# A change to a kernel

A Trainium2 kernel in raw Bass for eight cores. Each change is traced through the code before it is run; then its result is given, and at the end why.

## The inputs

From the reference program:

~~~python
D_MODEL = 1024
BATCH = 8
SEQ = 2048
DEPTH = 1
DEC_BATCH = 128
DEC_SEQ = 8
PAST_LEN = 16384
MIX_WIDTH = D_MODEL
RET_WIDTH = MIX_WIDTH // 2
RET_HEADS = 4
RET_HD = RET_WIDTH // RET_HEADS
CONV_WIDTH = MIX_WIDTH - RET_WIDTH
CONV_K = 3
RET_CHUNK = 128
ROPE_BASE = 10000.0
D_FF = ((8 * D_MODEL + 3 * 256 - 1) // (3 * 256)) * 256
IN_COLS = 4 * RET_WIDTH + 3 * CONV_WIDTH
NORM_EPS = 1e-6
GN_EPS = 1e-5
def setup_inputs(seed: int = 0) -> dict:
    key = jax.random.key(seed)
    ks = jax.random.split(key, 16)
    f32 = jnp.float32
    nrm = lambda k, s, sc: jax.random.normal(k, s, f32) * sc
    return {
        "x_prompt": nrm(ks[0], (BATCH, SEQ, D_MODEL), 1.0),
        "x_sample": nrm(ks[1], (DEC_BATCH, DEC_SEQ, D_MODEL), 1.0),
        "state_conv": nrm(ks[2], (DEPTH, DEC_BATCH, CONV_K - 1, CONV_WIDTH), 1.0),
        "state_ret": nrm(ks[3], (DEPTH, DEC_BATCH, RET_HEADS, RET_HD, RET_HD), 0.5),
        "norm1_g": 1.0 + nrm(ks[4], (DEPTH, D_MODEL), 0.01),
        "w_in": nrm(ks[5], (DEPTH, D_MODEL, IN_COLS), D_MODEL ** -0.5),
        "conv_w": nrm(ks[6], (DEPTH, CONV_K, CONV_WIDTH), 0.5),
        "ret_gn_g": 1.0 + nrm(ks[7], (DEPTH, RET_WIDTH), 0.01),
        "w_out": nrm(ks[8], (DEPTH, MIX_WIDTH, D_MODEL), MIX_WIDTH ** -0.5),
        "norm2_g": 1.0 + nrm(ks[9], (DEPTH, D_MODEL), 0.01),
        "w_gate": nrm(ks[10], (DEPTH, D_MODEL, D_FF), D_MODEL ** -0.5),
        "w_up": nrm(ks[11], (DEPTH, D_MODEL, D_FF), D_MODEL ** -0.5),
        "w_down": nrm(ks[12], (DEPTH, D_FF, D_MODEL), D_FF ** -0.5),
        "norm_f_g": 1.0 + nrm(ks[13], (D_MODEL,), 0.01),
    }
~~~

## The kernel

This version passes the check below. Parts that the changes do not touch are left out, as marked.

~~~python
import numpy as np
from contextlib import ExitStack
import concourse.bass as bass
import concourse.mybir as mybir
from concourse.bass_utils import run_bass_kernel_spmd
F32 = mybir.dt.float32
BF16 = mybir.dt.bfloat16
AF = mybir.ActivationFunctionType
ALU = mybir.AluOpType
D = 1024
SEQ = 2048
NCORES = 8
DEC_PER = 16
DEC_SEQ = 8
PAST_LEN = 16384
H = 4
HD = 128
CW = 512
DFF = 2816
NFC = 22
INC = 3584
NT = 17
SMP = 16
EPS = 1e-6
GN_EPS = 1e-5
NGU = 11
HB = DEC_PER // 2
HALF_POS = SEQ // 2
SOON = 4
LATER = 10
NFA = 8
NFB = NFC - NFA
MIX = [[0, 1, 2, 3], [4, 5, 6, 7], [8, 9, 10, 11], [12, 13, 14, 15], [SMP]]
FFN = [[0, 1, 2, 3], [4, 5, 6, 7], [8, 9, 10], [11, 12, 13], [14, 15, SMP]]
PASSES = FFN + FFN
CLOSING = FFN[-1][-1]
IN_FFN = "FDEUITA"
BQ, BK, BV, BG, BB, BC, BX = range(7)
CONV_BLK = (BC, BX, BB)
LOAD_ORDER = (BQ, BK, BV, BG, BC, BX, BB)
FIRST = ("K0 Y0 K0 X0 Y0 X0 K0 Y0 K0 P0 X0 P0 X0 P0 Y0 Q0 K0 P0 K0 X4 Q0 Y4 Q0*2 K0 P4 Q0 K0 Q0 Q4 Q0 Q4 Q0 R0.00 K0 Q0 "
         "R0.01 Q0 P1 R0.02 Q4 Q0*2 R0.03 R0.10 G4 Y1 X1 C0 Z4 G0 R0.11 P1 C0 G0 X1 G0*2 R0.12 R0.20 C0 R0.04 R0.13 C0*2 "
         "R0.14 P1 Y1 R0.21 C0 R0.22 R0.30 X1 C0 Y1 C0 R0.31 C0*3 R0.23 R0.32 R0.24 X1 C0 P1 R0.33 Y1 ")
MIDDLE = ("Qn Xm Qn {0} Qn {1} Pm {0} {2} Qn J4 Gn Rn.00 Gn Ym Rn.01 {2} Ym Gn {2} Xm Qn Bo Rn.02 Qn No Bo Rn.03 Bo Gn S4 "
# ... lines 45 to 47 left out
LAST = ("G3 Q3*2 G3 Q3 R3.00 Q3 A1 S4*2 L0 G3 Q3 A0 G3 R3.01 B2 S4 R3.02 Q3 B2 N2 R3.03 M2 B2*2 R3.10 N2 Q3 M2 R3.11 Q3 "
         "V4 Q3 R3.12 B2*2 H2 R3.04 H2 B2 N2 M2 R3.13 Q3 H2 R3.20 B2 Q3 R3.14 B4 N2 C3 L0 R3.21 Q3 C3*2 A2 M2 R3.22 L0 C3 "
         "R3.30 C3 B4 R3.23 L0 R3.31 C3 R3.24 C3 R3.32 N4 C3 H2 C3 R3.33 C3 R3.34 C3 M4 H4 C3 ")
DRAIN = ("F0 W0 F0*2 B3 V3 B3 F0 B3 F0 B3 F0 M3 N3 M3 F0 N3 F0 W0 H3 N3 B3 F0 A3 H3 B3 M3 F0 H3 F0*2 N3 B3*2 F0*3 H3 M3 F0 ")
FIRST_PASS = ("F1*4 A4 F1*2 I0*4 F1*2 L0 F1*8 L0 D0*8 T0*4 F2*2 L0 F2*4 I1*4 F2*6 L0 F2*4 D1*8 L0 T1*4 F3*6 I2*3 F3*4 L0 F3*6 "
# ... lines 53 to 78 left out
WORK = _work()
def qstep(g, k):
    if g == 4:
        return k, 0
    return (k // 4, k % 4) if g == 0 else (k % 3, k // 3)
def cstep(g, k):
    if g == 4:
        return None, k
    if g == 0:
        return k % 4, k // 4
    return k // 3, k % 3
def dstep(g, k):
    return (k % 4, k // 4) if g == 0 else (k // 2, k % 2)
def ffn_range(g):
    return (0, NFA) if g < 5 else (NFA, NFC)
def _count():
    bank, tp, so, oo, xo, no, ro, eo, fo, io = {}, {}, {}, {}, {}, {}, {}, {}, {}, {}
    def b(key):
        bank[key] = len(bank)
    for st, g, k in WORK:
        T = PASSES[g] if st in IN_FFN else MIX[g]
# ... lines 100 to 156 left out
BANK, TP, SO, OO, XO, NO, RO, EO, FO, IO = _count()
BY_F = sorted(FO, key=FO.get)
IO_A = [sum(k < len(T) for T in FFN) for k in range(4)]
BY_ON = sorted(OO, key=OO.get)
BY_X = sorted(XO, key=XO.get)
BY_N = sorted(NO, key=NO.get)
def _const_tables():
    half = HD // 2
# ... lines 165 to 170 left out
    for t in range(NT):
# ... lines 172 to 174 left out
        else:
            pos = (PAST_LEN + (p % DEC_SEQ)).astype(np.float32)
            power = (p % DEC_SEQ) + 1.0 - DEC_SEQ
        ang = (pos[:, None] * inv[None, :]).astype(np.float32).astype(np.float64)
        cs[:, t, 0, :] = np.cos(ang)
        cs[:, t, 1, :] = np.sin(ang)
        sig[:, t, :] = gam[None, :] ** (-power[:, None]) * (HD ** -0.5)
        geps[:, t, :] = GN_EPS * gam[None, :] ** (-2.0 * power[:, None])
    j = p[:, None]
    i = p[None, :]
    mask_p = (j <= i).astype(np.float32)
    mask_s = ((j <= i) & (j // DEC_SEQ == i // DEC_SEQ)).astype(np.float32)
    m1 = (p[:, None] // DEC_SEQ == np.arange(DEC_PER)[None, :]).astype(np.float32)
    return cs, sig, geps, mask_p, mask_s, m1, gam ** float(SEQ - HALF_POS), gam ** float(DEC_SEQ)
def build_program():
    _, _, _, _, _, _, g_end, g_smp = _const_tables()
    nc = bass.Bass("TRN2", target_bir_lowering=False)
    def din(name, shape, dt=F32):
        return nc.dram_tensor(name, list(shape), dt, kind="ExternalInput").ap()
    def dout(name, shape, dt=F32):
        return nc.dram_tensor(name, list(shape), dt, kind="ExternalOutput").ap()
    def dtmp(name, shape, dt):
        return nc.dram_tensor(name, list(shape), dt, kind="Internal").ap()
# ... lines 198 to 206 left out
    g2b_d = din("g2b", [128, D])
    gfb_d = din("gfb", [128, D])
    gngT_d = din("gngT", [128, 4])
    cwT_d = din("cwT", [128, 4, 3])
# ... lines 211 to 216 left out
    ident_d = din("ident", [128, 128])
    y_d = dout("y", [NT * 128, D])
    convp_d = dout("convp", [2, CW])
    retp_d = dout("retp", [H, HD, HD])
# ... lines 221 to 224 left out
    with ExitStack() as st:
        def sb(stack, name, shape, dt=F32):
            return stack.enter_context(nc.sbuf_tensor(name, [128] + list(shape), dt))
        def sem(name):
            return st.enter_context(nc.semaphore(name))
        xr = [sb(st, "xr%d" % i, [D]) for i in range(2)]
        junk = sb(st, "junk", [D], BF16)
        identf = sb(st, "identf", [128])
# ... lines 233 to 235 left out
        ms = sb(st, "ms", [3 * NT])
        rstd = sb(st, "rstd", [3 * NT])
        with ExitStack() as mix:
            order = (BG, BQ, BK, BV, BC, BX, BB)
# ... lines 240 to 268 left out
            ST = sb(mix, "ST", [H, 128], BF16)
# ... lines 270 to 279 left out
            gvar = sb(mix, "gvar", [H])
            grstd = sb(mix, "grstd", [H])
            gnmr = sb(mix, "gnmr", [H])
            m1c = sb(mix, "m1c", [DEC_PER])
            halo = sb(mix, "halo", [4, 2])
            convT = sb(mix, "convT", [4, 32])
            sc_tok = xTs
            convs_o = Ccps
            convp_o = u[:, 0:512].rearrange("p (c n) -> p c n", c=4)
            Tst = ra[0][:, :].rearrange("p (h v) -> p h v", h=H)
        ffn = st.enter_context(ExitStack())
        gu = [sb(ffn, "gu%d" % i, [8, 2, 256], BF16) for i in range(4)]
        wdnA = sb(ffn, "wdnA", [NFA, D], BF16)
        gu += [sb(ffn, "gu%d" % i, [8, 2, 256], BF16) for i in (4, 5, 6)]
        h2T = sb(ffn, "h2T", [NT, 8, 128], BF16)
        sgg = [sb(ffn, "sgg%d" % i, [512], BF16) for i in range(2)]
        xr += [sb(ffn, "xr%d" % i, [D]) for i in (2, 3)]
        aT = sb(ffn, "aT", [2 * NFA, 512], BF16)
        gu += [sb(ffn, "gu%d" % i, [8, 2, 256], BF16) for i in (7, 8, 9, 10)]
        wdnB = sb(ffn, "wdnB", [NFB, D], BF16)
        gfb = sb(ffn, "gfb_sb", [D])
        banks = [st.enter_context(nc.psum_tensor("pb%d" % i, [128, 512], F32)) for i in range(4)]
        pS = st.enter_context(nc.psum_tensor("pS", [128, 4, 128], F32))
        pO = st.enter_context(nc.psum_tensor("pO", [128, 4, 128], F32))
        pI = st.enter_context(nc.psum_tensor("pI", [128, 4, 128], F32))
        pT = st.enter_context(nc.psum_tensor("pT", [128, 8, 128], BF16))
        id_in, g1_in, g2_in, gf_in, const_in = sem("id_in"), sem("g1_in"), sem("g2_in"), sem("gf_in"), sem("const_in")
        w_in_in = [sem("w_in_in%d" % i) for i in range(7)]
        w_out_in = sem("w_out_in")
        gu_in = [sem("gu_in%d" % j) for j in range(NGU)]
        wdn_in = [sem("wdn_in%d" % i) for i in range(4)]
        xin_in = [sem("xin_in%d" % i) for i in range(2)]
        x_first = [sem("x_first%d" % i) for i in range(3)]
        xr_in = [sem("xr_in%d" % i) for i in range(2)]
        xb_in = [sem("xb_in%d" % i) for i in range(4)]
        cs_in = [sem("cs_in%d" % i) for i in range(3)]
        decay_in = sem("decay_in")
        rf_in = [sem("rf_in%d" % i) for i in range(2)]
        h2T_in = [sem("h2T_in%d" % i) for i in range(5)]
        sc_in, h1_in = sem("sc_in"), sem("h1_in")
        g1_full, g1_done = sem("g1_full"), sem("g1_done")
        x2_out = [sem("x2_out%d" % i) for i in range(2)]
        rf_out = [sem("rf_out%d" % i) for i in range(2)]
        y_out = [sem("y_out%d" % i) for i in range(4)]
        xs_out = [sem("xs_out%d" % i) for i in range(4)]
        h2_out = [sem("h2_out%d" % i) for i in range(2)]
        cvp_out, cvs_out, rp_out = sem("cvp_out"), sem("cvs_out"), sem("rp_out")
        bank_full = [sem("bank_full%d" % i) for i in range(4)]
        pt_full, s_full, o_full, i_full = sem("pt_full"), sem("s_full"), sem("o_full"), sem("i_full")
        bank_free = [sem("bank_free%d" % i) for i in range(4)]
        pt_free, s_free, o_free = sem("pt_free"), sem("s_free"), sem("o_free")
        sq_done = [sem("sqx_done"), sem("sqh_done"), sem("sqy_done")]
        rbf_done, warm = sem("rbf_done"), sem("warm")
        identb_done, hb0_done, hb3_done, y_done = sem("identb_done"), sem("hb0_done"), sem("hb3_done"), sem("y_done")
        ag_done, convT_done, own = sem("ag_done"), sem("convT_done"), sem("dve_own")
        qk_done, vblk_done, gn_done, pool_own = sem("qk_done"), sem("vblk_done"), sem("gn_done"), sem("pool_own")
        rs_done = [sem("rsx_done"), sem("rsh_done"), sem("rsy_done")]
        block = st.enter_context(nc.Block())
        def filled(e, key):
            n = BANK[key]
            e.wait_ge(bank_full[n % 4], n // 4 + 1)
            return banks[n % 4]
        def drained(e, key):
            n = BANK[key]
            e.wait_ge(bank_free[n % 4], n // 4 + 1)
        def free_sem(key):
            return bank_free[BANK[key] % 4]
        def turned(e, key):
            e.wait_ge(pt_full, TP[key] + 1)
        def turned_out(e, key):
            e.wait_ge(pt_free, TP[key] + 1)
        def h1(g):
            return h1s if g == 4 else h1T[g % 2]
        def slot(t):
            return 4 if t == SMP else t % 4
        def cols(t):
            return slice(0, 128) if t == SMP else slice(128 * (t % 4), 128 * (t % 4) + 128)
        def before(seq, t):
            i = seq.index(t)
            return seq[i - 1] if i else None
        def x_buf(i):
            if 2 <= i < 5:
                return (xr[0][:, :], xr[1][:, :], Rf[0][:, :, :].rearrange("p b v -> p (b v)"))[i - 2], x_first[i - 2], 16
            n = i if i < 2 else i - 3
            return xin[n % 2][:, :], xin_in[n % 2], 16 * (n // 2 + 1)
        def h2_stored(e, n):
            for i in range(2):
                e.wait_ge(h2_out[i], 16 * ((n + 2 - i) // 2))
        def a_slot(g, fc):
            return NFA * (g % 2) + fc if g < 5 else fc % (2 * NFA)
        def h1_in_place(e, t):
            if ("x", t) in TP:
                turned_out(e, ("x", t))
            else:
                e.wait_ge(h1_in, 16 * (XO[t] - 4))
        def last_conv(g):
            return ("c", 4, None, 2) if g == 4 else ("c", g, 3, 2)
        def tensor_program(pe):
            def bank_for(key):
                n = BANK[key]
                if n >= 4:
                    pe.wait_ge(bank_free[n % 4], n // 4)
                return banks[n % 4], bank_full[n % 4]
            def dense(key, chunks, N):
                bk, done = bank_for(key)
                for i, (lhsT, rhs) in enumerate(chunks):
                    ins = pe.matmul(bk[:, 0:N], lhsT=lhsT, rhs=rhs, start=(i == 0), stop=(i == len(chunks) - 1))
                ins.then_inc(done, 1)
            def dense4(key, w):
                bk, done = bank_for(key)
                for c in range(4):
                    for kc in range(8):
                        ins = pe.matmul(bk[:, c * 128:(c + 1) * 128], lhsT=w[:, kc, c * 128:(c + 1) * 128],
                                        rhs=h1s[:, kc, :], start=(kc == 0), stop=(kc == 7))
                ins.then_inc(done, 1)
            def turn(key, count, src):
                n = TP[key]
                if n:
                    pe.wait_ge(pt_free, n)
                for a in range(count):
                    ins = pe.transpose(out=pT[:, a, :], in_=src(a), identity=identb[:, :])
                ins.then_inc(pt_full, 1)
# ... lines 402 to 407 left out
            for stage, g, k in WORK:
                T = PASSES[g] if stage in IN_FFN else MIX[g]
                N = 128 * len(T)
# ... lines 411 to 450 left out
                elif stage == "R":
# ... lines 452 to 463 left out
                    elif r == 2:
                        pe.wait_ge(s_free, SO[t] + 1)
                        drained(pe, ("q", t, BV))
                        if OO[t]:
                            pe.wait_ge(o_free, OO[t])
# ... lines 469 to 484 left out
                elif stage == "S":
# ... lines 486 to 507 left out
                    elif k == 10:
                        pe.wait_ge(s_free, SO[SMP] + 1)
                        drained(pe, ("xt", 7))
                        pe.wait_ge(o_free, OO[SMP])
                        for h in range(4):
# ... lines 513 to 519 left out
                elif stage == "B":
# ... lines 521 to 524 left out
                    turned_out(pe, ("on", t))
                    drained(pe, last_conv(g))
                    dense(("o", t, half), [(src[:, kc, cols(t)], w_out[half][:, kc, :]) for kc in range(8)], 512)
                elif stage == "F":
# ... lines 529 to 536 left out
                elif stage == "D":
# ... lines 538 to 543 left out
                    for fc in range(f0, f1):
                        if k == 0 and fc in (f0, f1 - 2, f1 - 1):
                            drained(pe, ("f", g, max(fc, f1 - 3), 1))
                        ins = pe.matmul(bk[:, :], lhsT=aT[:, a_slot(g, fc), s * 128:(s + 1) * 128],
                                        rhs=wd[:, fc - f0, half * 512:(half + 1) * 512], start=(fc == f0), stop=(fc == f1 - 1))
                    ins.then_inc(done, 1)
        def scalar_program(act):
            prior = []
            def square(kind, n, col, src):
                if prior:
                    act.wait_ge(*prior.pop())
                prior.append((sq_done[kind], n + 1))
                c = kind * NT + col
                act.activation(out=junk[:, :], in_=src, func=AF.Square, scale=1.0 / 32.0,
                               accum_out=ss[:, c:c + 1]).then_inc(sq_done[kind], 1)
            act.wait_ge(pool_own, 1)
            act.activation(out=junk[:, 0:4], in_=mhalf[:, :], func=AF.Silu).then_inc(warm, 1)
            prior.append((warm, 1))
            def normed(t):
                act.wait_ge(gn_done, OO[t] + 1)
                prior_tile = before(BY_ON, t)
                if prior_tile is not None:
                    turned(act, ("on", prior_tile))
                for h in range(4):
                    ins = act.activation(out=on[:, h * 128:(h + 1) * 128], in_=pO[:, h, :], func=AF.Identity,
                                         scale=grstd[:, h:h + 1], bias=gnmr[:, h:h + 1])
                ins.then_inc(o_free, 1)
            for stage, g, k in WORK:
                T = PASSES[g] if stage in IN_FFN else MIX[g]
                N = 128 * len(T)
# ... lines 574 to 606 left out
                elif stage == "C":
                    cc, i = cstep(g, k)
                    if i == 0:
                        bk = filled(act, ("c", g, cc, 0))
                        if 0 < g < 4:
                            drained(act, ("c", g - 1, cc, 2))
                        dst = Ccps[:, :, :] if g == 4 else Ccp[cc][:, :]
                        act.activation(out=dst, in_=bk[:, :], func=AF.Copy).then_inc(free_sem(("c", g, cc, 0)), 1)
# ... lines 615 to 643 left out
                elif stage == "N":
                    t = T[k]
                    drained(act, ("o", t, 1))
                    square(1, NO[t], t, xr[NO[t] % 2][:, :])
                elif stage == "M":
                    t = T[k]
                    drained(act, ("o", t, 1))
                    act.dma_start(out=x2_s[t], in_=xr[NO[t] % 2][:, :]).then_inc(x2_out[NO[t] % 2], 16)
                elif stage == "H":
                    t = T[k]
                    act.wait_ge(hb3_done, NO[t] + 1)
                    act.dma_start(out=h2_s[t], in_=hb3[NO[t] % 2][:, :]).then_inc(h2_out[NO[t] % 2], 16)
                elif stage == "F" and k % 2 == 0:
# ... lines 657 to 659 left out
                    if n >= 2:
                        drained(act, ("f",) + BY_F[n - 2] + (1,))
                    act.activation(out=sgg[n % 2][:, 0:N], in_=bk[:, 0:N], func=AF.Silu).then_inc(free_sem(("f", g, fc, 0)), 1)
                elif stage == "E":
                    t = T[k]
                    drained(act, ("d", g, k, 0))
                    if t == CLOSING:
                        act.wait_ge(*prior.pop())
                        for half in range(2):
                            drained(act, ("d", g, k, half))
                            part = slice(half * 512, (half + 1) * 512)
                            c = 2 * NT + t if half == 0 else 3 * NT
                            act.activation(out=junk[:, part], in_=xr[k][:, part], func=AF.Square, scale=1.0 / 32.0,
                                           accum_out=ss[:, c:c + 1]).then_inc(sq_done[2], 1)
                    else:
                        drained(act, ("d", g, k, 1))
                        square(2, EO[t], t, xr[k][:, :])
        def vector_program(dve):
            owned = [0]
            def mark(ins):
                owned[0] += 1
                ins.then_inc(own, 1)
            def settle():
                dve.wait_ge(own, owned[0])
# ... lines 684 to 697 left out
            def gated(t, dst, gate):
                turned(dve, ("on", t))
                if 4 <= t < SMP:
                    filled(dve, ("o", t - 4, 1))
                for h in range(4):
                    ins = dve.scalar_tensor_tensor(out=dst[:, h, cols(t)], in0=pT[:, h, :], scalar=gngT[:, h:h + 1],
                                                   in1=gate[:, h, cols(t)], op0=ALU.mult, op1=ALU.mult)
                ins.then_inc(pt_free, 1)
            def taps(out, src, cc, L):
                mark(dve.tensor_scalar(out=out, in0=src(2), scalar1=cwT[:, cc, 2:3], scalar2=None, op0=ALU.mult))
                for j in (1, 0):
                    settle()
                    mark(dve.scalar_tensor_tensor(out=out, in0=src(j), scalar=cwT[:, cc, j:j + 1], in1=out,
                                                  op0=ALU.mult, op1=ALU.add))
            dve.wait_ge(id_in, 16)
            dve.tensor_copy(out=identb[:, :], in_=identf[:, :]).then_inc(identb_done, 1)
            dve.wait_ge(g1_done, 2)
            for stage, g, k in WORK:
                T = PASSES[g] if stage in IN_FFN else MIX[g]
                N = 128 * len(T)
                if stage == "Y":
                    t = T[k]
                    i = XO[t]
                    dve.wait_ge(rs_done[0], i + 1)
                    if 0 < i < 6:
                        turned(dve, ("x", BY_X[i - 1]))
                    elif i:
                        h1_in_place(dve, BY_X[i - 1])
                    dve.scalar_tensor_tensor(out=hb0[:, :], in0=x_buf(i)[0], scalar=rstd[:, t:t + 1], in1=g1b[:, :],
                                             op0=ALU.mult, op1=ALU.mult).then_inc(hb0_done, 1)
                elif stage == "Z":
                    bk = filled(dve, "z")
                    dve.wait_ge(const_in, 80)
                    dve.tensor_copy(out=us[:, :, 0:2], in_=bk[:, 0:128].rearrange("p (b j) -> p b j", j=2)
                                    ).then_inc(free_sem("z"), 1)
                    drained(dve, "z")
                elif stage == "Q":
                    blk, s = qstep(g, k)
                    t = T[s]
                    if blk != BV:
# ... lines 738 to 745 left out
                        dve.tensor_tensor(out=ra[i % 2][:, :].rearrange("p (h t d) -> p h t d", h=4, t=2), in0=ps4, in1=cos,
                                          op=ALU.mult)
                        dve.tensor_tensor(out=rm[i % 2][:, :].rearrange("p (h t d) -> p h t d", h=4, t=2),
                                          in0=ps4[:, :, ::-1, :], in1=sin, op=ALU.mult).then_inc(free_sem(("q", t, blk)), 1)
                elif stage == "C" and g == 4:
                    cc, i = cstep(g, k)
                    u3 = us[:, :, :].rearrange("p (c b) l -> p c b l", c=4)
                    if i == 1:
                        drained(dve, ("c", 4, None, 0))
                        bk = filled(dve, ("c", 4, None, 1))
                        dve.tensor_tensor(out=us[:, :, 2:10], in0=bk[:, :].rearrange("p (b l) -> p b l", l=DEC_SEQ),
                                          in1=Ccps[:, :, :].rearrange("p c (b l) -> p (c b) l", l=DEC_SEQ),
                                          op=ALU.mult).then_inc(free_sem(("c", 4, None, 1)), 1)
                        drained(dve, ("c", 4, None, 1))
                        for c in range(4):
                            taps(Ccps[:, c, :].rearrange("p (b l) -> p b l", l=DEC_SEQ),
# ... lines 762 to 764 left out
                    elif i == 2:
                        bk = filled(dve, ("c", 4, None, 2))
                        settle()
                        dve.tensor_tensor(out=oTs[:, 4:8, :], in0=bk[:, :].rearrange("p (c n) -> p c n", c=4),
                                          in1=Ccps[:, :, :], op=ALU.mult).then_inc(free_sem(("c", 4, None, 2)), 1)
                elif stage == "C":
                    cc, i = cstep(g, k)
# ... lines 772 to 777 left out
                    elif i == 1:
                        if g == 0:
                            settle()
                            mark(dve.memset(u[:, 0:2], 0.0))
                        drained(dve, ("c", g, cc, 0))
                        bk = filled(dve, ("c", g, cc, 1))
                        dve.tensor_tensor(out=u[:, 2:514], in0=bk[:, :], in1=Ccp[cc][:, :],
                                          op=ALU.mult).then_inc(free_sem(("c", g, cc, 1)), 1)
                        drained(dve, ("c", g, cc, 1))
                        settle()
                        taps(Ccp[cc][:, :], lambda j: u[:, j:j + 512], cc, 512)
# ... lines 789 to 798 left out
                    else:
# ... lines 800 to 803 left out
                        dve.tensor_tensor(out=oT[:, 4 + cc, :], in0=bk[:, :], in1=Ccp[cc][:, :],
                                          op=ALU.mult).then_inc(free_sem(("c", g, cc, 2)), 1)
                elif stage == "V":
                    nr = 32 if g == 4 else 2
# ... lines 808 to 811 left out
                elif stage == "R":
                    s, r = divmod(k, 5)
                    t = T[s]
                    if r == 1:
# ... lines 816 to 818 left out
                        dve.tensor_tensor(out=ST[:, :, :], in0=pS[:, :, :],
                                          in1=maskp[:, :].unsqueeze(1).to_broadcast([128, 4, 128]),
                                          op=ALU.mult).then_inc(s_free, 1)
                    elif r == 2:
                        spread(t)
                    elif r == 4:
                        drained(dve, ("g", g, 3))
                        gated(t, oT, sgT)
                elif stage == "S":
                    if k == 1:
                        dve.wait_ge(s_full, SO[SMP] + 1)
                        dve.tensor_tensor(out=STs[:, :, :], in0=pS[:, :, :],
                                          in1=masks[:, :].unsqueeze(1).to_broadcast([128, 4, 128]),
                                          op=ALU.mult).then_inc(s_free, 1)
                    elif 2 <= k < 10:
                        it = k - 2
                        for q4 in range(2):
                            bk = filled(dve, ("st", it, q4))
                            part = Rf[it % 2][:, 4 * q4:4 * q4 + 4, :]
                            dve.scalar_tensor_tensor(out=part, in0=part, scalar=float(g_smp[it // 2]),
                                                     in1=bk[:, :].rearrange("p (b v) -> p b v", b=4),
                                                     op0=ALU.mult, op1=ALU.add).then_inc(free_sem(("st", it, q4)), 1)
                    elif k == 10:
                        spread(SMP)
                    elif k == 12:
                        drained(dve, ("g", 4, 0))
                        gated(SMP, oTs, sgTs)
                elif stage == "B":
                    s, half = divmod(k, 2)
                    t = T[s]
                    n = NO[t]
                    bk = filled(dve, ("o", t, half))
                    dve.wait_ge(xr_in[n % 2], 16 * (n // 2 + 1))
                    part = xr[n % 2][:, half * 512:(half + 1) * 512]
                    dve.tensor_tensor(out=part, in0=bk[:, :], in1=part, op=ALU.add).then_inc(free_sem(("o", t, half)), 1)
                elif stage == "M":
                    t = T[k]
                    n = NO[t]
                    dve.wait_ge(g2_in, 16)
                    dve.wait_ge(rs_done[1], n + 1)
                    if n >= 2:
                        dve.wait_ge(h2_out[n % 2], 16 * (n // 2))
                    dve.scalar_tensor_tensor(out=hb3[n % 2][:, :], in0=xr[n % 2][:, :], scalar=rstd[:, NT + t:NT + t + 1],
                                             in1=g2b[:, :], op0=ALU.mult, op1=ALU.mult).then_inc(hb3_done, 1)
                elif stage == "F" and k % 2:
                    fc = ffn_range(g)[0] + k // 2
                    drained(dve, ("f", g, fc, 0))
                    bk = filled(dve, ("f", g, fc, 1))
                    dve.tensor_tensor(out=aT[:, a_slot(g, fc), 0:N], in0=bk[:, 0:N], in1=sgg[FO[g, fc] % 2][:, 0:N],
                                      op=ALU.mult).then_inc(free_sem(("f", g, fc, 1)), 1)
                elif stage == "D":
                    s, half = dstep(g, k)
                    bk = filled(dve, ("d", g, s, half))
                    dve.wait_ge(xb_in[s], 16 * IO[g, s])
                    part = xr[s][:, half * 512:(half + 1) * 512]
                    dve.tensor_tensor(out=part, in0=bk[:, :], in1=part, op=ALU.add).then_inc(free_sem(("d", g, s, half)), 1)
                elif stage == "U":
                    t = T[k]
                    dve.wait_ge(gf_in, 16)
                    dve.wait_ge(rs_done[2], EO[t] + 1)
                    c = 2 * NT + t
                    for part in (slice(0, 512), slice(512, 1024)) if t == CLOSING else (slice(0, 1024),):
                        dve.scalar_tensor_tensor(out=xr[k][:, part], in0=xr[k][:, part], scalar=rstd[:, c:c + 1],
                                                 in1=gfb[:, part], op0=ALU.mult, op1=ALU.mult).then_inc(y_done, 1)
        def gpsimd_program(pool):
            owned = [0]
            def mark(ins):
                owned[0] += 1
                ins.then_inc(pool_own, 1)
            def settle():
                pool.wait_ge(pool_own, owned[0])
            def load_w_in(blk):
                pool.dma_start(out=w_in[blk][:, :, :], in_=w_in_d[:, blk * 512:(blk + 1) * 512].rearrange("(kc p) n -> p kc n", p=128)
                               ).then_inc(w_in_in[blk], 16)
            def load_gu(j):
                if j == 0:
                    filled(pool, ("g", 3, 3))
                elif j < 4:
                    filled(pool, ("q", 15, BV))
                elif j == 4:
                    filled(pool, ("o", 15, 1))
                    pool.wait_ge(hb3_done, NT)
                    h2_stored(pool, NT - 1)
                    pool.wait_ge(rp_out, 16)
                    pool.wait_ge(cvp_out, 16)
                for tt, src in enumerate((w_gate_d, w_up_d)):
                    pool.dma_start(out=gu[j][:, :, tt, :], in_=src[:, j * 256:(j + 1) * 256].rearrange("(kc p) n -> p kc n", p=128)
                                   ).then_inc(gu_in[j], 16)
            def power(kind, n, t):
                c = kind * NT + t
                pool.wait_ge(sq_done[kind], n + 1)
                mark(pool.tensor_scalar(out=ms[:, c:c + 1], in0=ss[:, c:c + 1], scalar1=EPS, scalar2=None, op0=ALU.add))
                settle()
                pool.tensor_tensor(out=rstd[:, c:c + 1], in0=ms[:, c:c + 1], in1=mhalf[:, 0:1],
                                   op=ALU.pow).then_inc(rs_done[kind], 1)
            def head_norm(t):
                n = OO[t]
                pool.wait_ge(ag_done, n + 1)
                if n:
                    pool.wait_ge(o_free, n)
                pool.wait_ge(decay_in, 32)
                pool.tensor_tensor(out=gvar[:, :], in0=bnag[:, :, 1], in1=geps[:, t, :], op=ALU.add)
                mark(pool.tensor_scalar(out=gnmr[:, :], in0=bnag[:, :, 0], scalar1=-1.0, scalar2=None, op0=ALU.mult))
                settle()
                mark(pool.tensor_tensor(out=grstd[:, :], in0=gvar[:, :], in1=mhalf[:, :], op=ALU.pow))
                settle()
                pool.tensor_tensor(out=gnmr[:, :], in0=gnmr[:, :], in1=grstd[:, :], op=ALU.mult).then_inc(gn_done, 1)
            mark(pool.memset(mhalf[:, :], -0.5))
            mark(pool.memset(qf[0:1, 0, :], 1.0))
            settle()
            paced = None
            for stage, g, k in WORK:
                T = PASSES[g] if stage in IN_FFN else MIX[g]
                if stage == "X":
                    power(0, XO[T[k]], T[k])
                elif stage == "K" and k < 7:
                    load_w_in(LOAD_ORDER[k])
                elif stage == "K":
                    half = k - 7
# ... lines 938 to 940 left out
                elif stage == "Q":
                    blk, s = qstep(g, k)
                    t = T[s]
                    if blk != BV:
                        i = RO[t, blk]
                        drained(pool, ("q", t, blk))
                        if 4 <= t < SMP:
                            pool.wait_ge(i_full, t - 3)
# ... lines 949 to 956 left out
                elif stage == "J":
                    it = k
                    h, b0 = it // 2, (it % 2) * HB
                    if it == 0:
                        drained(pool, ("q", SMP, BV))
                        pool.wait_ge(const_in, 80)
                    else:
                        filled(pool, ("st", it - 1, 1))
                    pool.tensor_tensor(out=Vblk[:, :, :],
                                       in0=v_tok[:, 4, h * 128:(h + 1) * 128].unsqueeze(1).to_broadcast([128, HB, 128]),
                                       in1=m1c[:, b0:b0 + HB].unsqueeze(2).to_broadcast([128, HB, 128]),
                                       op=ALU.mult).then_inc(vblk_done, 1)
                elif stage == "S" and k == 10:
                    head_norm(SMP)
                elif stage == "N":
                    power(1, NO[T[k]], T[k])
                elif stage == "E" and T[k] == CLOSING:
                    c = 2 * NT + CLOSING
                    pool.wait_ge(sq_done[2], NT)
                    mark(pool.tensor_scalar(out=ms[:, c:c + 1], in0=ss[:, c:c + 1], scalar1=EPS, scalar2=None, op0=ALU.add))
                    settle()
                    pool.wait_ge(sq_done[2], NT + 1)
                    mark(pool.tensor_tensor(out=ms[:, c:c + 1], in0=ms[:, c:c + 1], in1=ss[:, 3 * NT:3 * NT + 1], op=ALU.add))
                    settle()
                    pool.tensor_tensor(out=rstd[:, c:c + 1], in0=ms[:, c:c + 1], in1=mhalf[:, 0:1],
                                       op=ALU.pow).then_inc(rs_done[2], 1)
                elif stage == "E":
                    power(2, EO[T[k]], T[k])
                elif stage == "F":
                    paced = ("f", g, ffn_range(g)[0] + k // 2, k % 2)
# ... lines 987 to 990 left out
                elif stage == "W":
                    half = k % 2
                    if g:
                        filled(pool, paced)
                    cols_ = slice(half * 512, (half + 1) * 512)
                    if g == 0:
                        filled(pool, last_conv(3))
# ... lines 998 to 1002 left out
        def sync_program(sp):
            def load_x(i):
                dst, arrived, _ = x_buf(i)
                t = BY_X[i]
                sp.dma_start(out=dst, in_=x_d[t * 128:(t + 1) * 128, :]).then_inc(arrived, 16)
            def load_xr(n):
                t = BY_N[n]
                sp.dma_start(out=xr[n % 2][:, :], in_=x_d[t * 128:(t + 1) * 128, :]).then_inc(xr_in[n % 2], 16)
            def load_cs(i):
                part = (slice(0, 4), slice(4, SMP), slice(SMP, NT))[i]
                sp.dma_start(out=cs[:, part, :, :], in_=cs_d[:, part, :, :]).then_inc(cs_in[i], 16)
            def load_state(it):
                h, b0 = it // 2, (it % 2) * HB
                sp.dma_start(out=Rf[it % 2][:, :, :], in_=sr_d[b0:b0 + HB, h, :, :].rearrange("b d v -> d b v")
                             ).then_inc(rf_in[it % 2], 16)
            def at_once(stage, g, k):
                T = PASSES[g] if stage in IN_FFN else MIX[g]
# ... lines 1020 to 1058 left out
                    elif g == 2:
                        h1_in_place(sp, BY_X[-1])
                    elif g == 3:
                        filled(sp, ("o", SMP, 1))
                        for i in range(2):
                            sp.wait_ge(rf_out[i], 64)
                        sp.wait_ge(cvs_out, 16)
                    h2_stored(sp, max(NO[t] for t in T))
                    for t in T:
                        sp.dma_start_transpose(out=h2T[:, t, :, :], in_=h2_s[t]).then_inc(h2T_in[g], 16)
                elif stage == "T":
                    drained(sp, ("d", g, k, 0))
                    drained(sp, ("d", g, k, 1))
                    sp.dma_start(out=x2_s[T[k]], in_=xr[k][:, :]).then_inc(xs_out[k], 16)
                elif stage == "I":
                    if g == 0:
                        sp.wait_ge(hb3_done, NT)
                        for i in range(2):
                            sp.wait_ge(x2_out[i], 16 * ((NT + 1 - i) // 2))
                    elif g <= 5:
                        sp.wait_ge(xs_out[k], 16 * (IO[g, k] - 1))
                    else:
                        sp.wait_ge(y_out[k], 16 * (IO[g, k] - IO_A[k] - 1))
                    if g >= 5:
                        sp.wait_ge(xs_out[k], 16 * IO_A[k])
                    if g == 5 and k == 0:
                        sp.dma_start(out=gfb[:, :], in_=gfb_d).then_inc(gf_in, 16)
                    sp.dma_start(out=xr[k][:, :], in_=x2_s[T[k]]).then_inc(xb_in[k], 16)
            def soon(stage, g, k):
                T = PASSES[g] if stage in IN_FFN else MIX[g]
                if stage == "S" and 2 <= k < 10:
                    it = k - 2
                    h, b0 = it // 2, (it % 2) * HB
                    drained(sp, ("st", it, 0))
                    drained(sp, ("st", it, 1))
                    sp.dma_start(out=rets_d[b0:b0 + HB, h, :, :].rearrange("b d v -> d b v"), in_=Rf[it % 2][:, :, :]
                                 ).then_inc(rf_out[it % 2], 16)
                elif stage == "V":
                    drained(sp, ("v", g))
                    if g == 4:
                        sp.dma_start(out=convs_d, in_=convs_o[0:32, :, :].rearrange("p c n -> p (c n)")).then_inc(cvs_out, 16)
                    else:
                        sp.dma_start(out=convp_d, in_=convp_o[0:2, :, :].rearrange("p c n -> p (c n)")).then_inc(cvp_out, 16)
                elif stage == "R" and k == 17 and g == 3:
                    sp.wait_ge(rbf_done, 16)
                    sp.dma_start(out=retp_d.rearrange("h d v -> d h v"), in_=Tst[:, :, :]).then_inc(rp_out, 16)
                elif stage == "M" and NO[T[k]] + 2 < NT:
                    n = NO[T[k]]
                    sp.wait_ge(hb3_done, n + 1)
                    sp.wait_ge(x2_out[n % 2], 16 * (n // 2 + 1))
                    load_xr(n + 2)
                elif stage == "U":
                    t = T[k]
                    sp.wait_ge(y_done, EO[t] + 1)
                    if t == CLOSING:
                        sp.dma_start(out=y_d[t * 128:(t + 1) * 128, 0:512], in_=xr[k][:, 0:512]).then_inc(y_out[k], 16)
                        sp.wait_ge(y_done, EO[t] + 2)
                        sp.dma_start(out=y_d[t * 128:(t + 1) * 128, 512:1024], in_=xr[k][:, 512:1024]).then_inc(y_out[k], 16)
                    else:
                        sp.dma_start(out=y_d[t * 128:(t + 1) * 128, :], in_=xr[k][:, :]).then_inc(y_out[k], 16)
            def later(stage, g, k):
                if stage == "S" and 2 <= k < 8:
                    it = k - 2
                    sp.wait_ge(rf_out[it % 2], 16 * (it // 2 + 1))
                    load_state(it + 2)
            load_x(0)
            sp.dma_start(out=identf[:, :], in_=ident_d).then_inc(id_in, 16)
            sp.dma_start(out=g1b[0:1, :], in_=g1_d).then_inc(g1_in, 16)
            load_cs(0)
            load_x(1)
            for n in range(len(WORK) + LATER):
                if n < len(WORK):
                    at_once(*WORK[n])
                if SOON <= n < len(WORK) + SOON:
                    soon(*WORK[n - SOON])
                if n >= LATER:
                    later(*WORK[n - LATER])
            for s in range(4):
                sp.wait_ge(y_out[s], 16 * (sum(s < len(T) for T in FFN) + int(s == FFN[-1].index(CLOSING))))
            for q in (cvp_out, cvs_out, rp_out):
                sp.wait_ge(q, 16)
            for s in range(4):
                sp.wait_ge(xs_out[s], 16 * IO_A[s])
            for i in range(2):
                sp.wait_ge(rf_out[i], 64)
        block.tensor(tensor_program)
        block.scalar(scalar_program)
        block.vector(vector_program)
        block.gpsimd(gpsimd_program)
        block.sync(sync_program)
    return nc
_CACHE = {}
def kernel(x_prompt, x_sample, state_conv, state_ret, norm1_g, w_in, conv_w, ret_gn_g, w_out, norm2_g,
           w_gate, w_up, w_down, norm_f_g):
    f = lambda a: np.ascontiguousarray(np.asarray(a, dtype=np.float32))
    x_prompt, x_sample, state_conv, state_ret = f(x_prompt), f(x_sample), f(state_conv), f(state_ret)
    if "nc" not in _CACHE:
        _CACHE["nc"] = build_program()
        _CACHE["consts"] = _const_tables()
    nc = _CACHE["nc"]
    cs, sig, geps, mask_p, mask_s, m1, _, _ = _CACHE["consts"]
    shared = {
        "w_in": f(w_in)[0], "w_out": f(w_out)[0], "w_gate": f(w_gate)[0], "w_up": f(w_up)[0],
        "w_down": f(w_down)[0],
        "g1": f(norm1_g)[0:1],
        "g2b": np.ascontiguousarray(np.broadcast_to(f(norm2_g)[0][None, :], (128, D))),
        "gngT": np.ascontiguousarray(f(ret_gn_g)[0].reshape(4, 128).T),
        "cwT": np.ascontiguousarray(f(conv_w)[0].reshape(3, 4, 128).transpose(2, 1, 0)),
        "gfb": np.ascontiguousarray(np.broadcast_to(f(norm_f_g)[None, :], (128, D))),
        "cs": cs, "sig": sig, "geps": geps, "mask_p": mask_p, "mask_s": mask_s, "m1": m1,
        "ident": np.eye(128, dtype=np.float32),
    }
    in_maps = []
# ... lines 1172 to 1179 left out
    R = res.results
    y_prompt = np.stack([R[c]["y"][:SEQ] for c in range(NCORES)], 0)
    y_sample = np.concatenate([R[c]["y"][SEQ:].reshape(DEC_PER, DEC_SEQ, D) for c in range(NCORES)], 0)
    convp = np.stack([R[c]["convp"] for c in range(NCORES)], 0)[None]
    retp = np.stack([R[c]["retp"] for c in range(NCORES)], 0)[None]
    convs = np.concatenate([R[c]["convs"].reshape(DEC_PER, 2, CW) for c in range(NCORES)], 0)[None]
    rets = np.concatenate([R[c]["rets"] for c in range(NCORES)], 0)[None]
    return (y_prompt.astype(np.float32), y_sample.astype(np.float32), convp.astype(np.float32),
            retp.astype(np.float32), convs.astype(np.float32), rets.astype(np.float32))
~~~

## The check

Each version is built for the chip and then run in the instruction-level simulator with its race detector on. The run must end, and the outputs must be finite and agree with the reference within bounds. A version can fail by a data race, a semaphore race, a deadlock, NaN or inf, wrong values, a read of memory that it has not written, or a refusal by the build. The simulator fills memory that was never written with NaN and refuses most reads of bytes that still belong to an earlier tile.

## Change 1, to the kernel above

~~~diff
--- before.py
+++ after.py
@@ -332,6 +332,7 @@
         rbf_done, warm = sem("rbf_done"), sem("warm")
         identb_done, hb0_done, hb3_done, y_done = sem("identb_done"), sem("hb0_done"), sem("hb3_done"), sem("y_done")
         ag_done, convT_done, own = sem("ag_done"), sem("convT_done"), sem("dve_own")
+        closing_g = sem("closing_g")
         qk_done, vblk_done, gn_done, pool_own = sem("qk_done"), sem("vblk_done"), sem("gn_done"), sem("pool_own")
         rs_done = [sem("rsx_done"), sem("rsh_done"), sem("rsy_done")]
         block = st.enter_context(nc.Block())
@@ -875,11 +876,20 @@
                 elif stage == "U":
                     t = T[k]
                     dve.wait_ge(gf_in, 16)
-                    dve.wait_ge(rs_done[2], EO[t] + 1)
                     c = 2 * NT + t
-                    for part in (slice(0, 512), slice(512, 1024)) if t == CLOSING else (slice(0, 1024),):
-                        dve.scalar_tensor_tensor(out=xr[k][:, part], in0=xr[k][:, part], scalar=rstd[:, c:c + 1],
-                                                 in1=gfb[:, part], op0=ALU.mult, op1=ALU.mult).then_inc(y_done, 1)
+                    if t == CLOSING:
+                        for half in range(2):
+                            drained(dve, ("d", g, k, half))
+                        dve.tensor_tensor(out=gfb[:, :], in0=xr[k][:, :], in1=gfb[:, :], op=ALU.mult).then_inc(closing_g, 1)
+                        dve.wait_ge(closing_g, 1)
+                        dve.wait_ge(rs_done[2], EO[t] + 1)
+                        for part in (slice(0, 512), slice(512, 1024)):
+                            dve.tensor_scalar(out=gfb[:, part], in0=gfb[:, part], scalar1=rstd[:, c:c + 1], scalar2=None,
+                                              op0=ALU.mult).then_inc(y_done, 1)
+                    else:
+                        dve.wait_ge(rs_done[2], EO[t] + 1)
+                        dve.scalar_tensor_tensor(out=xr[k][:, :], in0=xr[k][:, :], scalar=rstd[:, c:c + 1],
+                                                 in1=gfb[:, :], op0=ALU.mult, op1=ALU.mult).then_inc(y_done, 1)
         def gpsimd_program(pool):
             owned = [0]
             def mark(ins):
@@ -1111,9 +1121,9 @@
                     t = T[k]
                     sp.wait_ge(y_done, EO[t] + 1)
                     if t == CLOSING:
-                        sp.dma_start(out=y_d[t * 128:(t + 1) * 128, 0:512], in_=xr[k][:, 0:512]).then_inc(y_out[k], 16)
+                        sp.dma_start(out=y_d[t * 128:(t + 1) * 128, 0:512], in_=gfb[:, 0:512]).then_inc(y_out[k], 16)
                         sp.wait_ge(y_done, EO[t] + 2)
-                        sp.dma_start(out=y_d[t * 128:(t + 1) * 128, 512:1024], in_=xr[k][:, 512:1024]).then_inc(y_out[k], 16)
+                        sp.dma_start(out=y_d[t * 128:(t + 1) * 128, 512:1024], in_=gfb[:, 512:1024]).then_inc(y_out[k], 16)
                     else:
                         sp.dma_start(out=y_d[t * 128:(t + 1) * 128, :], in_=xr[k][:, :]).then_inc(y_out[k], 16)
             def later(stage, g, k):
~~~

### Trace

1. Hunks in order.
 - Semaphores: one new name, `closing_g = sem("closing_g")`.
 - Vector stage U: for `CLOSING` (tile 16, slot k=2 of `FFN[-1]`), the two in-place products on `xr[2]` become `gfb = xr[2]*gfb` over 1024 columns, counted on `closing_g`, then two `tensor_scalar` by `rstd[:, 2*NT+16]` in place on `gfb` halves, counted on `y_done`. The wait on `rs_done[2]` moves after the product, and two `drained` waits are added. Other tiles keep the former instruction over the full width.
 - Sync `soon`, stage U: the two closing stores read `gfb` halves instead of `xr[k]` halves.

2. Resources. No buffer is added. The named semaphores sum to roughly 105; one more is far below the 256 which the Trainium skill gives per core. `gfb` is `[128, 1024]` F32, the same shape and dtype as `xr[2]`, so each half is `[128, 512]` and the DRAM destination `y_d[2048:2176, 0:512]` matches.

3. Operands. `tensor_tensor` has two SBUF inputs, both starting at partition 0, so no quadrant mismatch arises. `tensor_scalar` with a `[128,1]` F32 pointer and `scalar2=None` is the form already in `taps`. Input and output are identical views. The skill's 2x_2P warning concerns partial overlap at a shift. Here every element is written at its own read address, and the half at 512 is disjoint from the half at 0, so exact in-place is safe.

4. Does the product read `xr[2]` before D has finished it? Stage D writes each half with `.then_inc(free_sem(("d", g, s, half)), 1)`. The new lines `for half in range(2): drained(dve, ("d", g, k, half))` wait on those very counts, `n // 4 + 1` on `bank_free[n % 4]`, for g=9, k=2. Dense D groups give one increment per key, so the count cannot be reached by a later bank user before this one. Both halves are settled, including the same-engine read-after-write hazard.

5. Can that wait hang? The producer of the counts is Vector's own stage D, which must stand earlier in its program. In the version before, U waited for `rs_done[2] >= 17`, which Pool raises only after ACT squares both halves, and ACT waits on the same `d` counts. A D placed after U would already have hung the passing kernel. No new cycle forms, and `closing_g` is raised by the instruction just ahead of its wait.

6. Is the weight vector present in `gfb`? Sync loads it at `if g == 5 and k == 0`, incrementing `gf_in` by 16, and every U begins with `dve.wait_ge(gf_in, 16)`. Before the product, only that one load writes it. It is therefore whole before the product, and no second load overwrites the result.

7. ACT reads `xr[2]` for the two closing squares while Vector reads it for the product. Before, the overwrite of `xr[2]` had to follow `rs_done`. Now the closing U never writes `xr[2]`, so this is read beside read. ACT's output goes to `junk` and `ss`, neither of them touched. Moving the `rs_done` wait later leaves nothing exposed on that side.

8. `gfb` read-after-write and scalar. Product incs `closing_g` to 1; `dve.wait_ge(closing_g, 1)` precedes the first `tensor_scalar`. Then `dve.wait_ge(rs_done[2], EO[t] + 1)`, where EO[16]=16 (Pool's `sq_done[2] >= NT` for the first half agrees), so 17; Pool's final `pow` for this column supplies it. Both inputs of the scaling are ordered by semaphore.

9. Does any other tile still want the unscaled `gfb`? Sixteen earlier U's read it on Vector. If a U stood after the closing one, it would multiply by a spoiled vector. The pass order comes from `_work`, whose lines are left out. The printed counts point to closing last: U's store waits `EO[t] + 1`, and the closing tile alone adds two to `y_done`, waited at 17 and 18 of a total of 18. E's order also ends at 16, as `sq_done[2] >= NT` needs all preceding squares.

10. Does the overwrite of `gfb` race the read by U of tile 15, with no count between them? Both are Vector instructions. A completed D count orders U15 only if U15 precedes that D, which is unseen. What remains is write after read on one engine. The skill states that Vector's queue is strict FIFO and that the next op does not start until the 8-stage pipe empties; its measured hazards are stale reads after writes. A later instruction's write cannot precede an earlier instruction's input read under that rule. The passing code also calls `settle()` before `memset(u[:, 0:2], 0.0)`, which follows tap reads, so the printed lines give no clear unwaited example of this kind. A detector stricter than the engine would object here; this is the residual doubt.

11. Stores. First half: `sp.wait_ge(y_done, 17)`, then DMA of `gfb[:, 0:512]`, while Vector may still write columns 512 to 1023; disjoint bytes. Second: 18, then the other half. `y_done` is raised by Vector alone, in order. The 17th increment is the first closing half, since sixteen tiles gave one each. Nothing writes `gfb` afterwards, and the final wait on `y_out[2]` counts five stores plus one, unchanged.

12. Values. `(x*g)*rstd` replaces `(x*rstd)*g`, all F32, a rounding difference only. For ordinary tiles the slice becomes `[:, :]`, which equals `slice(0, 1024)`; their `rs_done` wait is kept in the else branch, ahead of the product.

13. Weighing. Nothing certain to fail was found. The riskiest new access is the in-place overwrite of `gfb`: against the read by U of tile 15 the printed lines show only Vector's FIFO, its own product is ordered by `dve.wait_ge(closing_g, 1)`, its stores by the two `y_done` waits. The forecast is a pass, with a data race on the `gfb` overwrite as the second possibility.

Verdict before the run: it passes the check (chance of passing: 75 in 100).

### Result

The version passed the check. It also gave the right result on a Trainium2 chip.

## Why change 1 passed

A near version failed with a data race:

~~~text
RaceCondition: Single-core race (core 0)
READ(xr2) without proper synchronization with prior op WRITE(xr2) which is DVE instruction #697, but this READ is only synchronized with DVE instructions through #696.
Prior Instruction I-8139 : DVE TensorTensor out=[dt.float32@xr2_set+512:[[1024, 128], [1, 512]]] in=[dt.float32@pb3_set:[[512, 128], [1, 512]], dt.float32@xr2_set+512:[[1024, 128], [1, 512]]] op=AluOpType.add  update:S[bank_free3]++1
Current Instruction I-8145 : DVE TensorTensor out=[dt.float32@gfb_sb_set:[[1024, 128], [1, 1024]]] in=[dt.float32@xr2_set:[[1024, 128], [1, 1024]], dt.float32@gfb_sb_set:[[1024, 128], [1, 1024]]] op=AluOpType.mult  update:S[closing_g]++1
~~~

From that version to this one:

~~~diff
--- before.py
+++ after.py
@@ -879,5 +879,6 @@
                     c = 2 * NT + t
                     if t == CLOSING:
-                        dve.wait_ge(sq_done[2], NT)
+                        for half in range(2):
+                            drained(dve, ("d", g, k, half))
                         dve.tensor_tensor(out=gfb[:, :], in0=xr[k][:, :], in1=gfb[:, :], op=ALU.mult).then_inc(closing_g, 1)
                         dve.wait_ge(closing_g, 1)
~~~

The weakest place is the full-width read of `xr[k]` in the new `tensor_tensor`. Stage D writes both halves of that buffer on the same engine, and the product now runs ahead of the `rs_done[2]` wait that used to cover them. The loop `for half in range(2): drained(dve, ("d", g, k, half))` waits on the two counts that stage D's adds raise, so both writes are complete before the read.

The near version had `dve.wait_ge(sq_done[2], NT)` there. ACT's closing loop raises `sq_done[2]` to 17 after the square of half 0, for which it waits on the half-0 count alone. That left the half-1 add uncovered. The message says so: I-8139 writes `xr2_set+512` and updates `bank_free3`, and I-8145 reads all 1024 columns while "only synchronized with DVE instructions through #696".

The rule, from the message and from the Vector engine page of the Trainium skill, is that program order on Vector does not make a read after a write safe; a wait or an explicit drain must. The later steps keep it: `dve.wait_ge(closing_g, 1)` before the scaling, and `y_done` counts 17 and 18 before the stores.

The trace in hindsight. The forecast was right. Step 4 decided it: it matched the two `drained` waits to stage D's increments and named the same-engine read-after-write hazard, which is the near version's fault. Step 10 gives the drain rule without its limit.

Step 9 rested on `_work`, which is left out; that the closing U comes last was inferred from printed counts. Step 10 left the overwrite of `gfb` after U15's read as a doubt. The pass shows only that the detector reported nothing for this pair; for the chip the skill's FIFO statement speaks, and the chip run gave the right result. The drain statement carries less than step 10 says: the Vector engine page adds that a next op that is not held starts earlier. Step 2's "roughly 105" is exactly 105 by the printed `sem` calls, far below 256.

To carry over. When a Vector read of a buffer is moved ahead of the wait that covered it, check that the new wait covers every Vector write to the bytes read, each half included; another engine's count that follows only the earlier half does not cover the later.
